# A change to a kernel

A Trainium2 kernel in raw Bass for eight cores. Each change is traced through the code before it is run; then its result is given, and at the end why.

## The inputs

From the reference program:

~~~python
D_MODEL = 1024
BATCH = 8
SEQ = 2048
DEPTH = 1
DEC_BATCH = 128
DEC_SEQ = 8
PAST_LEN = 16384
PAGE_SIZE = 128
D_A = D_MODEL
D_B = D_MODEL
K_A = 3
K_B = 31
PLE_DIM = 256
EPS = 1e-6
LN_EPS = 1e-5
SPLITS = [D_A, 2 * D_A, 3 * D_A, 4 * D_A,
          4 * D_A + D_B, 4 * D_A + 2 * D_B, 4 * D_A + 3 * D_B,
          4 * D_A + 3 * D_B + D_MODEL]
D_IN = 4 * D_A + 3 * D_B + 2 * D_MODEL
kernel_name = "hybrid_shortconv_conformer_conv_decoder_step"
def setup_inputs(seed: int = 0) -> dict:
    key = jax.random.key(seed)
    ks = jax.random.split(key, 24)
    f32 = jnp.float32
    def nrm(k, shape, scale):
        return jax.random.normal(k, shape, f32) * scale
    return {
        "x_prompt": nrm(ks[0], (BATCH, SEQ, D_MODEL), 1.0),
        "x_sample": nrm(ks[1], (DEC_BATCH, DEC_SEQ, D_MODEL), 1.0),
        "state_conv_a": nrm(ks[2], (DEPTH, DEC_BATCH, K_A - 1, D_A), 1.0),
        "state_conv_b": nrm(ks[3], (DEPTH, DEC_BATCH, K_B - 1, D_B), 0.5),
        "p_prompt": nrm(ks[4], (DEPTH, BATCH, SEQ, PLE_DIM), 1.0),
        "p_sample": nrm(ks[5], (DEPTH, DEC_BATCH, DEC_SEQ, PLE_DIM), 1.0),
        "g_mix": 1.0 + nrm(ks[6], (DEPTH, D_MODEL), 0.02),
        "w_in": nrm(ks[7], (DEPTH, D_MODEL, D_IN), D_MODEL ** -0.5),
        "w_conv_a": nrm(ks[8], (DEPTH, K_A, D_A), K_A ** -0.5),
        "w_out_a": nrm(ks[9], (DEPTH, D_A, D_MODEL), D_A ** -0.5),
        "w_conv_b": nrm(ks[10], (DEPTH, K_B, D_B), K_B ** -0.5),
        "b_conv_b": nrm(ks[11], (DEPTH, D_B), 0.02),
        "ln_g": 1.0 + nrm(ks[12], (DEPTH, D_B), 0.02),
        "ln_b": nrm(ks[13], (DEPTH, D_B), 0.02),
        "w_out_b": nrm(ks[14], (DEPTH, D_B, D_MODEL), D_B ** -0.5),
        "w_o": nrm(ks[15], (DEPTH, D_MODEL, D_MODEL), D_MODEL ** -0.5),
        "w_pe": nrm(ks[16], (DEPTH, PLE_DIM, D_MODEL), PLE_DIM ** -0.5),
        "g_ple": 1.0 + nrm(ks[17], (DEPTH, D_MODEL), 0.02),
        "w_pg": nrm(ks[18], (DEPTH, D_MODEL, D_MODEL), D_MODEL ** -0.5),
        "g_final": 1.0 + nrm(ks[19], (D_MODEL,), 0.02),
    }
~~~

## The kernel

This version passes the check below. Parts that the changes do not touch are left out, as marked.

~~~python
import contextlib
import numpy as np
import concourse.bass as bass
import concourse.mybir as mybir
from concourse.bass_utils import run_bass_kernel_spmd
F32 = mybir.dt.float32
BF16 = mybir.dt.bfloat16
AF = mybir.ActivationFunctionType
ALU = mybir.AluOpType
D = 1024
NCH = 8
EPS = 1e-6
LN_EPS = 1e-5
NTOK = 2176
NTB = 1152
V_GMIX, V_GPLE, V_BCONV, V_BCONVS, V_LNG, V_LNB = 0, 8, 16, 24, 32, 40
V_WCA = 48
V_MA, V_MB = 72, 73
NV = 74
# ... lines 20 to 23 left out
NP = 512
# ... lines 25 to 37 left out
class Sched:
# ... lines 39 to 45 left out
    def add(self, eng, fn, reads=(), writes=(), dma=None):
        idx = len(self.ops)
        chan = eng if dma is None else ("dma", dma)
        writes = list(writes)
# ... lines 50 to 77 left out
        self.ops.append(dict(eng=eng, chan=chan, fn=fn, deps=keep, dma=dma, seq=seq,
                             signal=dma is not None))
# ... lines 80 to 82 left out
    def emit(self, final_wait_eng="sp"):
# ... lines 84 to 94 left out
        with contextlib.ExitStack() as st:
# ... lines 96 to 106 left out
            def run(engname, e):
                waited = {}
                for o in ops:
# ... lines 110 to 123 left out
                    if o["signal"]:
                        ins.then_inc(sems[o["chan"]], 16 if o["dma"] is not None else 1)
# ... lines 126 to 130 left out
            def _(e):
                run("pe", e)
            @block.scalar
            def _(e):
                run("act", e)
            @block.vector
            def _(e):
                run("dve", e)
            @block.gpsimd
            def _(e):
                run("pool", e)
            @block.sync
            def _(e):
# ... lines 144 to 147 left out
    def add(self, eng, fn, reads=(), writes=(), dma=None):
        return 0
def build_program():
# ... lines 151 to 176 left out
    lnd = [nc.dram_tensor(f"lnd{i}", [2, 2 * NP * b["wb"] // b["pb"]], F32).ap() for i, b in enumerate(BLOCKS)]
    wpgd = nc.dram_tensor("wpgd", [NCH, 128, D], BF16).ap()
    vsd = nc.dram_tensor("vsd", [NCH, 2, 128, WS], BF16).ap()
    with contextlib.ExitStack() as st:
        def sb(name, shape, dt):
            return st.enter_context(nc.sbuf_tensor("t_" + name, shape, dt))
        idb = sb("idb", [128, 128], BF16)
        onesf = sb("onesf", [128, 128], F32)
        vecs = sb("vecs", [128, NV], F32)
# ... lines 186 to 188 left out
        hista = sb("hista", [128, NCH, 32], F32)
        halo_s = sb("halo_s", [128, NCH, 2], F32)
        uT = sb("uT", [128, NCH, NTB], BF16)
# ... lines 192 to 194 left out
        NRING = 14
# ... lines 196 to 202 left out
        wpg_t = regb[:, 2 * D + 2 * NTB:(NCH + 2) * D + 2 * NTB].rearrange("p (k m) -> p k m", m=D)
# ... lines 204 to 210 left out
        gmix = vta.bitcast(F32)[:, 0:D]
        vt = [t[:, :, HV:WP] for t in vtf]
        vts = [vta[:, 4 * WP + 2 * WS * i:4 * WP + 2 * WS * (i + 1)].rearrange("p (s w) -> p s w", s=2)
               for i in range(2)]
        wdif = [[vta[:, 1536 * i + 512 * q:1536 * i + 512 * q + 512] for q in range(3)] for i in range(2)]
        sexts = sb("sexts", [128, 2, 80], F32)[:]
        NXS = 4
        xsa = sb("xs", [128, NXS * D], F32)
        xs = [xsa[:, D * i:D * i + D] for i in range(NXS)]
        SEXT0 = 6 * D
        mis = sb("mis", [128, SEXT0 + 4 * (1 + NP)], BF16)
        xn, xb = [[mis[:, 2 * D * q + D * i:2 * D * q + D * i + D] for i in range(2)] for q in range(2)]
        u2Ts = [mis[:, 4 * D + D * i:4 * D + D * i + D].rearrange("p (k t) -> p k t", t=128) for i in range(2)]
# ... lines 224 to 230 stand in the diff
        msq = sb("msq", [128, 64], F32)
        rsd = sb("rsd", [128, 64], F32)
        TW = 6 * D
        tmp = sb("tmp", [128, TW], F32)
        junk = tmp.bitcast(BF16)[:, 2 * TW - D:2 * TW]
        accs = sb("accs", [128, NTB], F32)
        accq = sb("accq", [128, NTB], F32)
        tas = [reg[:, NTB * i:NTB * (i + 1)] for i in range(NTA)] + [accs, accq]
        tan = [f"ta{i}" for i in range(NTA)] + ["accs", "accq"]
        vkeeps = [sb(f"vkeep{i}", [128, 2, 64], F32)[:] for i in range(3)]
        skeep = sb("skeep", [128, NCH, 34], F32)
        ps = st.enter_context(nc.psum_tensor("ps", [128, 8, 512], F32))
        psb = ps.bitcast(BF16)
        spans = {}
        def span(nm, region, a, b):
            spans.setdefault(nm, []).append((region, a, b))
        for i in range(NTA):
            span(f"ta{i}", "reg", 4 * NTB * i, 4 * NTB * (i + 1))
        for i in range(2):
            for q in range(8):
                span(f"R{i}_{q}", f"reg", 2 * RP * i, 2 * RP * (i + 1))
                span(f"Rs{i}_{q}", f"reg", 4 * RP + 2 * RS * i, 4 * RP + 2 * RS * (i + 1))
        for k in range(NCH):
            span(f"wpg{k}", "reg", 4 * D + 4 * NTB + 2 * D * k, 4 * D + 4 * NTB + 2 * D * (k + 1))
# ... lines 255 to 259 left out
        for k in range(NCH):
# ... lines 261 to 264 left out
            for u in range(2):
                span(f"ya{k}_{u}", f"y{k}", 0, 1)
            span(f"m{k}", f"y{k}", 0, 1)
            if k == 0:
                span("fz", "y0", 0, 1)
        for b in BLOCKS:
            w = 2 * b["wb"]
            for i in range(TW // w):
                span(f"tmp{w}_{i}", "tmp", w * i, w * i + w)
        for i, nm in enumerate(("A0", "A1", "B0", "B1")):
            for k in (2 * i, 2 * i + 1):
                span(nm, f"c{k}", 0, 2048)
        for i in range(2):
            span(f"xn{i}", "mis", 2 * D * i, 2 * D * i + 2 * D)
            span(f"xb{i}", "mis", 4 * D + 2 * D * i, 4 * D + 2 * D * i + 2 * D)
            span(f"u2T{i}", "mis", 8 * D + 2 * D * i, 8 * D + 2 * D * i + 2 * D)
            for h in range(2):
                span(f"xbh{i}{h}", "mis", 4 * D + 2 * D * i + D * h, 4 * D + 2 * D * i + D * h + D)
                span(f"u2h{i}{h}", "mis", 8 * D + 2 * D * i + D * h, 8 * D + 2 * D * i + D * h + D)
        for nm in ("sexth", "sext_0", "sext_1"):
            span(nm, "mis", 2 * SEXT0, 2 * SEXT0 + 8 * (1 + NP))
        for i, b in enumerate(BLOCKS):
            h = NP * b["wb"] // b["pb"]
            for q in range(3):
# ... lines 289 to 295 stand in the diff
            hw = NP * b["wb"] // b["pb"]
            for i in range((NXS * D - XT0) // hw):
                span(f"xt{hw}_{i}", "xsr", 4 * (XT0 + hw * i), 4 * (XT0 + hw * (i + 1)))
            if f"tmp{hw}_0" not in spans:
                for i in range(TW // hw):
                    span(f"tmp{hw}_{i}", "tmp", hw * i, hw * i + hw)
        span("junk", "tmp", TW - D // 2, TW)
        for i in range(2):
            for nm in (f"vt{i}_0", f"vt{i}_1", f"vt{i}z"):
                span(nm, "vt", 0, 8 * WP)
            for nm in (f"vts{i}h", f"vts{i}_0", f"vts{i}_1"):
                span(nm, "vt", 8 * WP + 4 * WS * i, 8 * WP + 4 * WS * (i + 1))
            for q in range(3):
                span(f"wd{i}{q}", "vt", 3072 * i + 1024 * q, 3072 * i + 1024 * q + 1024)
        span("gmix", "vt", 0, 4 * D)
        def meet(a, b):
            return any(r == q and a0 < b1 and b0 < a1 for r, a0, a1 in spans[a] for q, b0, b1 in spans[b])
        def kind(a):
            return a.split("_")[0] if a[:3] == "tmp" else a[:3].rstrip("0123456789_")
        for i in range(2):
            for h in range(2):
                span(f"Ah{i}{h}", f"c{2 * i + h}", 0, 2048)
                span(f"Bh{i}{h}", f"c{4 + 2 * i + h}", 0, 2048)
        alias = {a: [b for b in spans if kind(a) != kind(b) and meet(a, b)] for a in spans}
        def go(S, plan):
# ... lines 321 to 323 left out
            def palloc():
                p = pairs[pair_ctr[0] % len(pairs)]
                pair_ctr[0] += 1
                return 2 * p
            def pres(b):
                return [f"ps{b}", f"ps{b + 1}"]
            tmp_st = dict(k=0, w=0)
            def talloc():
                w = tmp_st["w"]
                k = tmp_st["k"] % (TW // w)
                tmp_st["k"] += 1
                return tmp[:, w * k:w * k + w], f"tmp{w}_{k}"
            BORDER = [7, 0, 1, 2, 3, 4, 5, 6]
            WL = plan or []
# ... lines 338 to 343 left out
            def pump(maxn=4):
                n = 0
                while n < maxn and wst["nl"] < len(WL) and wst["nl"] - NRING < wst["nd"]:
# ... lines 347 to 350 left out
                    src = wsrc(WL[t])
                    S.add("pool", lambda e, k=k, src=src: e.dma_start(out=ring[k][:, :], in_=src),
                          writes=[f"ring{k}"], dma=f"ring{k}")
            def wuse(nm, j, c0=0):
                t = len(used)
                used.append((nm, c0, j))
                if plan:
                    assert WL[t] == (nm, c0, j)
                    if t >= wst["nl"]:
                        pump(NRING)
                    assert t < wst["nl"] and t - NRING < wst["nd"]
                return t
# ... lines 363 to 377 left out
            def rms_stats(src_ap, src_res, half=False, sink=None):
                sap, sres = sink or (junk, "junk")
# ... lines 380 to 395 left out
            def sample_hist(j):
                S.add("pool", lambda e: e.dma_start(
                    out=vts[j % 2][:, :, 0:240], in_=sb_d[128 * j:128 * j + 128, :, :]),
                    writes=[f"vts{j % 2}h"], dma=f"vts{j % 2}")
# ... lines 400 to 458 left out
            def fill(nf):
# ... lines 460 to 462 left out
            def last_weights(nm, ks):
                t, src = {"wo": (wo_t, w_o), "wpe": (wpe_t, w_pe)}[nm]
# ... lines 465 to 520 left out
            def do_block(bi, blk):
                wb, pb = blk["wb"], blk["pb"]
                sw = wb - pb
                nb = NP // pb
                U = nb
# ... lines 526 to 531 left out
                nt = len(tiles)
# ... lines 533 to 541 left out
                def u_res(k, c0):
                    return [f"uT{t}" for t in range(c0 // 128, (c0 + wb + 127) // 128)]
                def pp(b):
                    return ps[:, b:b + 2, 0:wb]
                def rng(t, u):
                    return t[:, uw * u:uw * u + uw]
                def two(t):
                    return t[:, 0:uw].rearrange("p (s n) -> p s n", s=2)
                def proj(k_, u, src=None, res=None):
                    b = palloc()
                    mm8(b, k_, uT if src is None else src, u_res if res is None else res, u)
                    return b
                def pcols(a):
                    return a[:, :, 0:pb]
                def scols(a):
                    return a[:, :, pb:wb]
                def pph(a, u):
                    return a if U == 1 else a[:, u, :].rearrange("p (s n) -> p s n", s=2)
                def use_pairs(*p):
                    pairs[:] = p
                    pair_ctr[0] = 0
                pend_taps, pend_sums, pend_fin = [], [], []
                def flush(work):
                    while work:
                        work.pop(0)()
                def s2_proj(j):
                    kv, kg = wcol(4, j), wcol(5, j)
                    for u in range(U):
                        s2_unit(j, u, kv, kg)
                        if u == U - 1:
                            wdone(2)
                        if pend_taps:
                            pend_taps.pop(0)()
                    s2_out(j)
                def s2_unit(j, u, kv, kg):
# ... lines 577 to 587 stand in the diff
                        reads=pres(bv) + [tgr], writes=[f"vt{v}_{u}"])
                    if sw:
                        S.add("dve", lambda e, bv=bv, tg=tg, u=u: e.scalar_tensor_tensor(
                            out=vts[v][:, u, 240:304].rearrange("p (s n) -> p s n", s=2), in0=scols(two(tg)), scalar=1.0,
                            in1=scols(pp(bv)), op0=ALU.add, op1=ALU.mult),
                            reads=pres(bv) + [tgr], writes=[f"vts{v}_{u}"])
                        S.add("dve", lambda e, bv=bv, tg=tg, u=u: e.scalar_tensor_tensor(
                            out=vkeep[:, u, :].rearrange("p (s n) -> p s n", s=2), in0=scols(two(tg)), scalar=1.0,
                            in1=scols(pp(bv)), op0=ALU.add, op1=ALU.mult),
                            reads=pres(bv) + [tgr], writes=[f"{vn}{u}"])
                    if last:
                        S.add("dve", lambda e, bv=bv, tg=tg: e.scalar_tensor_tensor(
                            out=vkeep[:, :, 0:15], in0=two(tg)[:, :, NP - 15:NP], scalar=1.0,
                            in1=pp(bv)[:, :, NP - 15:NP], op0=ALU.add, op1=ALU.mult),
                            reads=pres(bv) + [tgr], writes=[f"{vn}{u}"])
                def s2_out(j):
                    v, vkeep, vn = j % 2, vkeeps[j % 3], f"vkeep{j % 3}_"
                    vres = [f"vt{v}_{u}" for u in range(U)]
                    kres = [f"{vn}{u}" for u in range(U)]
                    h0 = HV if bi else 0
                    S.add("sp", lambda e: e.dma_start(out=vd[bi][j, :, :, h0:].rearrange("s p w -> p s w"),
# ... lines 609 to 641 left out
                def s2_conv(j):
                    for _ in s2_conv_g(j):
                        pass
# ... lines 645 to 717 left out
                def ln_stats():
# ... lines 719 to 727 left out
                    tm, tv, ts = lt[0][:, 0:w], lt[0][:, w:2 * w], lt[0][:, 2 * w:4 * w]
                    tmr, tvr, tsr = lt[1][0] + "m", lt[1][0], lt[1][1]
# ... lines 730 to 754 left out
                def s3_chunk(j):
                    flush(pend_taps)
                    S.add("pool", lambda e: e.tensor_copy(out=sext[:, :, 0:1], in_=halo_s[:, j, :].unsqueeze(2)),
                          reads=[f"halo_s{j}"], writes=["sexth"])
                    if sw:
                        S.add("pool", lambda e: e.tensor_copy(
                            out=sexts[:, :, 0:16], in_=hista[:, j, :].rearrange("p (s w) -> p s w", s=2)),
                            reads=["hista"], writes=["sextsh"])
                    kh, kc = wcol(2, j), wcol(1, j)
                    for u in range(U):
                        s3_s(u, proj(kh, u), proj(kc, u))
                        if pend_sums:
                            pend_sums.pop(0)()
                    wdone(2)
                    if U == 1 and pend_sums:
                        pend_sums.pop(0)()
                    ts = [s3_taps(j, u) for u in range(U)] if j == NCH - 1 else None
                    kz, kb = wcol(3, j), wcol(0, j)
                    zs = [s3_z(u, proj(kz, u), proj(kb, u)) for u in range(U)]
                    wdone(2)
                    for u in range(U):
                        if ts is None:
                            pend_taps.append(lambda u=u: s3_gate(j, u, s3_taps(j, u), zs[u]))
                        else:
                            s3_gate(j, u, ts[u], zs[u])
# ... lines 780 to 789 stand in the diff
                    t, r = t0 or talloc()
                    t2 = two(t)
                    parts = [("", "h", pcols, sext[:, :, 0:NP], sext[:, :, 1:1 + NP])]
                    if sw:
                        parts.append(("s", "sh", scols, sexts[:, :, 0:64], sexts[:, :, 16:80]))
                    for (q, qh, cols, prev, cur) in parts:
                        rres = [f"sext{q}_{i}" for i in range(U)] + [f"sext{qh}", "vecs"]
                        o, rq = cols(t2), r + q
                        if t0 is None:
                            S.add("dve", lambda e, o=o, prev=prev: e.tensor_scalar(
                                out=o, in0=pph(prev, u), scalar1=wt[0], scalar2=None, op0=ALU.mult),
                                reads=rres, writes=[rq])
                        for p in ((0, 1) if U == 1 else (u,)):
                            src = prev[:, 1, :] if p == 0 else cur[:, 0, :]
                            if U == 1:
                                oo = o[:, p, :]
                            else:
                                oo, src = o, src.rearrange("p (s n) -> p s n", s=2)
                            S.add("dve", lambda e, oo=oo, src=src: e.scalar_tensor_tensor(
                                out=oo, in0=src, scalar=wt[1], in1=oo, op0=ALU.mult, op1=ALU.add),
                                reads=rres + [rq], writes=[rq])
                        S.add("dve", lambda e, o=o, cur=cur: e.scalar_tensor_tensor(
                            out=o, in0=pph(cur, u), scalar=wt[2], in1=o, op0=ALU.mult, op1=ALU.add),
                            reads=rres + [rq], writes=[rq])
                    return t2, r
                def s3_gate(j, u, t, z):
                    t2, r = t
                    S.add("dve", lambda e: e.tensor_tensor(
                        out=yaT[:, j, uw * u:uw * u + uw].rearrange("p (s n) -> p s n", s=2), in0=t2,
                        in1=two(z[0]), op=ALU.mult),
                        reads=[r, r + "s", z[1]], writes=[f"ya{j}_{u}", r, r + "s"])
                def s3_keep(j):
                    sres = [f"sext_{u}" for u in range(U)]
# ... lines 823 to 832 left out
                def s3_s(u, bh, bc):
                    th, thr = talloc()
                    S.add("act", lambda e: e.activation(out=two(th), in_=pp(bh), func=AF.Copy),
                          reads=pres(bh), writes=[thr])
                    S.add("dve", lambda e: e.tensor_tensor(out=pph(sext[:, :, 1:1 + NP], u), in0=pcols(pp(bc)),
                                                           in1=pcols(two(th)), op=ALU.mult),
                          reads=pres(bc) + [thr], writes=[f"sext_{u}"])
                    if sw:
                        S.add("dve", lambda e: e.tensor_tensor(out=pph(sexts[:, :, 16:80], u), in0=scols(pp(bc)),
                                                               in1=scols(two(th)), op=ALU.mult),
                              reads=pres(bc) + [thr], writes=[f"sexts_{u}"])
                def s3_z(u, bz, bb):
                    tz, tzr = talloc()
                    S.add("act", lambda e: e.activation(out=two(tz), in_=pp(bz), func=AF.Silu),
                          reads=pres(bz), writes=[tzr])
                    S.add("dve", lambda e: e.tensor_tensor(out=two(tz), in0=pp(bb), in1=two(tz), op=ALU.mult),
                          reads=pres(bb) + [tzr], writes=[tzr])
                    return tz, tzr
                hf = n
                own = [(tmp[:, hf * i:hf * i + 2 * hf], [f"tmp{hf}_{i}", f"tmp{hf}_{i + 1}"], 0)
                       for i in range(0, TW // hf - 1, 2)]
                ext = [(xsa[:, XT0 + hf * i:XT0 + hf * i + 2 * hf], [f"xt{hf}_{i}", f"xt{hf}_{i + 1}"], 1)
                       for i in range(0, (NXS * D - XT0) // hf - 1, 2)]
                pool = ext + own
                pst = dict(ext=True)
                def tget(stay=None):
                    ok = [i for i, t in enumerate(pool) if not (stay and t[2])]
                    return pool.pop(([i for i in ok if pool[i][2] == (stay is False)] or ok)[0])
                def tput(t):
                    if pst["ext"] or not t[2]:
                        pool.append(t)
                def tu(t, u):
                    return t[0][:, uw * u:uw * u + uw], t[1][u:u + 1] if U == 2 else t[1]
                def th(t, h, s):
# ... lines 867 to 880 stand in the diff
                    ca, cb = c0 if type(c0) is tuple else (c0, c0)
                    ta, tb = wuse("in", ja, ca), wuse("in", jb, cb)
                    ka, kb = ta % NRING, tb % NRING
                    i = gbuf[0] % 2
                    gbuf[0] += 1
                    d = (wdifx if ca != cb else wdif)[i]
                    ra, rb, rd = f"ring{ka}", f"ring{kb}", [f"w{'x' if ca != cb else 'd'}{i}{q}" for q in range(3)]
                    A, B = ring[ka], ring[kb]
                    for o, a, b, rs, w in ((d[0], B[:, 0:512], A[:, 0:512], [ra, rb], rd[0]),
                                           (d[1], B[:, 512:D], d[0], [rb, rd[0]], rd[1]),
                                           (B[:, 0:512], B[:, 512:D], B[:, 0:512], [rb], rb),
                                           (d[2], A[:, 512:D], d[1], [ra, rd[1]], rd[2])):
                        S.add("dve", lambda e, o=o, a=a, b=b: e.tensor_tensor(out=o, in0=a, in1=b, op=ALU.subtract),
                              reads=rs, writes=[w])
                    gw[c0, ja] = (ta, tb, ka, kb, d, rd)
                def ures(lo, hi):
                    return [f"uT{t}" for t in range(lo // 128, (hi + 127) // 128)]
                def g_pair(c0, ja, jb, evac, fill, mid):
                    ga, gb = tget(c0 == 8 or ja == 7), tget(c0 == 8 or jb == 7)
                    g_core((c0, ja), lambda s: th(gb, 1, s),
                           lambda w, h, s, src, sres: evac(*th((ga, gb)[w], h, s), src, sres), fill, mid)
                    return ga, gb
                def g_core(key, last_, evac, fill, mid, order=(1, 0)):
                    ta, tb, ka, kb, d, rd = gw.pop(key)
                    A, B, ra, rb = ring[ka], ring[kb], [f"ring{ka}"], [f"ring{kb}"]
                    X, C, Y = 0, 1, 2
                    def pt(b):
                        return ps[:, b, 0:wb]
                    def sub(s):
                        r1 = ures(wb * s, wb * s + wb)
                        r2 = ures(hf + wb * s, hf + wb * s + wb)
                        def prod(b, w, wr, src, sr, first):
                            for k in range(4):
                                S.add("pe", lambda e, k=k: e.matmul(
                                    pt(b), lhsT=w[:, 128 * k:128 * k + 128], rhs=src(k), start=first and k == 0,
                                    stop=k == 3, skip_group_check=True), reads=wr + sr, writes=[f"ps{b}"])
# ... lines 917 to 923 stand in the diff
                        v22, r22 = last_(s)
                        def plus(out, w):
                            S.add("dve", lambda e: e.tensor_tensor(out=out, in0=pt(X), in1=v22, op=ALU.add),
# ... lines 927 to 945 stand in the diff
                        for w in order:
                            evac(w, 1, s, *((v22, []) if w else (pt(C), [f"ps{C}"])))
                        fill()
                    for s in range(U):
                        sub(s)
# ... lines 951 to 1000 stand in the diff
                          reads=sres + ores, writes=ores)
                def halves(t_, src, res, u, b):
                    k_ = t_ % NRING
                    for si in range(2):
                        c0 = uw * u + wb * si
                        for q in range(2):
                            for k in range(4 * q, 4 * q + 4):
                                S.add("pe", lambda e, k=k, si=si, c0=c0: e.matmul(
                                    ps[:, b + si, 0:wb], lhsT=ring[k_][:, 128 * k:128 * k + 128],
                                    rhs=src[:, k, c0:c0 + wb], start=(k == 0), stop=(k == NCH - 1)),
                                    reads=[f"ring{k_}"] + res(k, c0), writes=[f"ps{b + si}"])
                            if (si, q) != (1, 1):
                                yield
                held = {}
                zs = [(j, u) for j in range(NCH) for u in range(U)]
                def cres(j, u):
                    return [f"c{j}_{u}"] if U == 2 else [f"c{j}_0", f"c{j}_1"]
# ... lines 1018 to 1025 left out
                def z_silu(i):
                    if i < len(zs):
                        j, u = zs[i]
                        c, r = rng(cbuf[:, j], u), cres(j, u)
                        S.add("act", lambda e: e.activation(out=c, in_=c, func=AF.Silu,
                                                            scale=vcol(V_LNG, j), bias=vcol(V_LNB, j)),
                              reads=r + ["vecs"], writes=r)
                def z_part(j, u):
# ... lines 1034 to 1036 left out
                    t_ = held["z", j]
# ... lines 1038 to 1060 left out
                tg, tah = {}, {}
                def gate_plain(j):
                    t_ = wuse("in", j, 7)
# ... lines 1064 to 1072 left out
                def gate_gen(j):
                    t_ = wuse("in", j, 7)
                    g = tget(False)
                    b = palloc()
                    yield from halves(t_, uT, u_res, 0, b)
                    o, r = tu(g, 0)
                    S.add("act", lambda e: e.activation(out=two(o), in_=pp(b), func=AF.Tanh, scale=0.5),
                          reads=pres(b), writes=r)
                    wfree(t_)
                    tg["a", j] = g
                def o_part(br, j, u):
                    src, sres = (yaT, "ya") if br == "a" else (cbufb, "yb")
# ... lines 1085 to 1089 left out
                    t_, g = held[br, j], tg[br, j]
# ... lines 1091 to 1150 left out
                def gates(br, c0, ja, jb, *parts, mids=()):
# ... lines 1152 to 1156 left out
                    def mid(end):
                        for _ in range(len(todo) if end else 1):
                            if todo:
                                todo.pop(0)()
# ... lines 1161 to 1201 left out
                def s6_B(ti):
                    sl = ti % 2
                    b = palloc()
                    for h in range(2):
# ... lines 1206 to 1210 left out
                        src = psb[:, b + h, 0:512].rearrange("p (k t) -> p k t", t=128)
# ... lines 1212 to 1217 left out
                def s6_C(ti, split=False):
                    sl = ti % 2
                    be, bg = palloc(), palloc()
                    if ti < nt - 1:
                        be, bg = bg, be
# ... lines 1223 to 1238 left out
                    if split:
                        for h in range(2):
                            S.add("act", lambda e, h=h: e.activation(out=B2[:, h], in_=ps[:, bg + h, :], func=AF.Tanh,
                                                                     scale=rs2_ap),
# ... lines 1243 to 1273 left out
                def s6_last(ti):
# ... lines 1275 to 1279 left out
                    for h in range(2):
                        rb = f"Bh{sl}{h}"
# ... lines 1282 to 1313 left out
                if bi == 0:
# ... lines 1315 to 1364 left out
                    s2_ev(1, 0, 4, 6)
# ... lines 1366 to 1369 left out
                    pump(NRING)
                    sample_hist(0)
                    sample_hist(1)
                    mm(3, 0)
                    wdone(2)
                    s2_ev(0, 1, 0, 2)
                    s2_out(0)
                    mm(3, 1)
                    wdone(2)
                    s2_ev(1, 1, 4, 6)
                    s2_out(1)
                    pair_ctr[0] = 0
                else:
                    use_pairs(3, 0, 1, 2)
                    s2_proj(0)
                    us_make(0)
                    us_make(1)
                    s2_proj(1)
# ... lines 1388 to 1409 stand in the diff
                else:
                    flush(pend_sums)
                    s2_conv(6)
                    c = pair_ctr[0]
                    lru = [pairs[(c + i) % 4] for i in range(4)]
                use_pairs(*lru)
                if not bi:
                    gate_plain(0)
                flush(pend_sums)
                gate_plain(1)
                if not bi:
                    us_make(2)
                g_weights(7, 2, 3)
                use_pairs(*(lru[0:2] if U == 2 else lru[2:3]))
                s2_conv(7)
                pgk = []
                def pg():
                    for _ in range(2):
                        if pgk:
                            pg_mul(pgk.pop(0))
                if not bi:
                    pg_tile(pool.pop([i for i, t in enumerate(pool) if not t[2]][-1]))
# ... lines 1432 to 1543 left out
        S = Sched(nc)
# ... lines 1545 to 1548 left out
def kernel(x_prompt, x_sample, state_conv_a, state_conv_b, p_prompt, p_sample,
# ... lines 1550 to 1556 left out
    vecs = np.zeros((128, NV), np.float32)
# ... lines 1558 to 1593 left out
    cols = np.arange(9 * D)
# ... lines 1595 to 1635 left out
~~~

## The check

Each version is built for the chip and then run in the instruction-level simulator with its race detector on. The run must end, and the outputs must be finite and agree with the reference within bounds. A version can fail by a data race, a semaphore race, a deadlock, NaN or inf, wrong values, a read of memory that it has not written, or a refusal by the build. The simulator fills memory that was never written with NaN and refuses most reads of bytes that still belong to an earlier tile. The race detector takes semaphore waits and drains, with what follows from them, as order. Queue order serves between TensorE's matmuls and transposes, except in the row-tile case below; on another engine it does not order a compute instruction's write after an earlier compute instruction's read, whatever the distance. It also counts as data races, when nothing orders them, two engines on one PSUM bank and 32-partition quadrant, reads included; two matmuls from different row tiles of one tiling mode into one bank and quadrant; and two Pool instructions in which different Q7 cores both read or both write the same 16 partitions, the cores being counted from each operand's start partition. A wait on an engine's compute instruction covers its earlier compute instructions. Most reads of SBUF or PSUM bytes last written under another tensor's name are refused, padding included.

## Change 1, to the kernel above

~~~diff
--- before.py
+++ after.py
@@ -224,7 +224,7 @@
         sext = mis.bitcast(F32)[:, SEXT0 // 2:SEXT0 // 2 + 2 * (1 + NP)].rearrange("p (s w) -> p s w", s=2)
         HMAX = NTB // 2
         XT0 = 2 * HMAX
-        wdifx = [[xsa.bitcast(BF16)[:, 4 * HMAX + 1536 * i + 512 * q:4 * HMAX + 1536 * i + 512 * q + 512]
+        wdifx = [[xsa.bitcast(BF16)[:, 8 * HMAX + 1536 * i + 512 * q:8 * HMAX + 1536 * i + 512 * q + 512]
                   for q in range(3)] for i in range(2)]
         pgo = [t[:, 12 * HMAX:12 * HMAX + D] for t in (xsa.bitcast(BF16), mis)]
         ssq = sb("ssq", [128, 64], F32)
@@ -289,7 +289,8 @@
                 span(f"us{i}{q}", "mis", 8 * h * q, 8 * h * (q + 1))
             span(f"us{i}3", "xsr", 0, 8 * h)
             for q in range(3):
-                span(f"wx{i}{q}", "xsr", 8 * HMAX + 3072 * i + 1024 * q, 8 * HMAX + 3072 * i + 1024 * (q + 1))
+                span(f"wx{i}{q}", "xsr", 16 * HMAX + 3072 * i + 1024 * q, 16 * HMAX + 3072 * i + 1024 * (q + 1))
+        span("ux2", "xsr", 8 * HMAX, 16 * HMAX)
         for i in range(NXS):
             span(f"xs{i}", "xsr", 4 * D * i, 4 * D * (i + 1))
         for b in BLOCKS:
@@ -577,11 +578,12 @@
                     bv = proj(kv, u)
                     bg = proj(kg, u)
                     s2_ev(j, u, bv, bg)
-                def s2_ev(j, u, bv, bg):
+                def s2_ev(j, u, bv, bg, t=None):
                     v, vkeep, vn = j % 2, vkeeps[j % 3], f"vkeep{j % 3}_"
-                    tg, tgr = talloc()
-                    S.add("act", lambda e, bg=bg, tg=tg: e.activation(out=two(tg), in_=pp(bg), func=AF.Tanh, scale=0.5),
-                          reads=pres(bg), writes=[tgr])
+                    tg, tgr = t or talloc()
+                    if t is None:
+                        S.add("act", lambda e, bg=bg, tg=tg: e.activation(out=two(tg), in_=pp(bg), func=AF.Tanh, scale=0.5),
+                              reads=pres(bg), writes=[tgr])
                     S.add("dve", lambda e, bv=bv, tg=tg, u=u: e.scalar_tensor_tensor(
                         out=pph(vt[v], u), in0=pcols(two(tg)), scalar=1.0, in1=pcols(pp(bv)),
                         op0=ALU.add, op1=ALU.mult),
@@ -780,10 +782,11 @@
                     pend_taps.append(lambda: s3_keep(j))
                 def s3_tap0(j, u):
                     t, r = talloc()
-                    S.add("act", lambda e: e.activation(
-                        out=two(t), in_=pph(sext[:, :, 0:NP], u), func=AF.Copy,
-                        scale=vecs[:, V_WCA + 3 * j:V_WCA + 3 * j + 1]),
-                        reads=[f"sext_{i}" for i in range(U)] + ["sexth", "vecs"], writes=[r])
+                    for q, cols, prev in [("", pcols, sext[:, :, 0:NP])] + ([("s", scols, sexts[:, :, 0:64])] if sw else []):
+                        S.add("act", lambda e, cols=cols, prev=prev: e.activation(
+                            out=cols(two(t)), in_=pph(prev, u), func=AF.Copy,
+                            scale=vecs[:, V_WCA + 3 * j:V_WCA + 3 * j + 1]),
+                            reads=[f"sext{q}_{i}" for i in range(U)] + [f"sext{q}h", "vecs"], writes=[r + q])
                     return t, r
                 def s3_taps(j, u, t0=None):
                     wt = [vecs[:, V_WCA + 3 * j + k:V_WCA + 3 * j + k + 1] for k in range(3)]
@@ -867,14 +870,20 @@
                     return t[0][:, hf * h + wb * s:hf * h + wb * s + wb], t[1][h:h + 1]
                 us = [(mis if q < 3 else xsa.bitcast(BF16))[:, 4 * hf * (q % 3):4 * hf * (q % 3 + 1)].rearrange(
                     "p (k t) -> p k t", k=4) for q in range(4)]
+                usr = [f"us{bi}{q}" for q in range(4)]
+                us2 = us[2]
+                def us_far():
+                    us[2], usr[2] = xsa.bitcast(BF16)[:, 4 * HMAX:8 * HMAX].rearrange("p (k t) -> p k t", k=4), "ux2"
+                def us_near():
+                    us[2], usr[2] = us2, f"us{bi}2"
                 def us_make(q):
                     a11, a12 = uT[:, 0:4, 0:hf], uT[:, 4:8, 0:hf]
                     a21, a22 = uT[:, 0:4, hf:N], uT[:, 4:8, hf:N]
                     o, a, b, op = [(us[0], a21, a22, ALU.add), (us[1], us[0], a11, ALU.subtract),
                                    (us[2], a12, us[1], ALU.subtract), (us[3], a11, a21, ALU.subtract)][q]
                     S.add("dve", lambda e: e.tensor_tensor(out=o, in0=a, in1=b, op=op),
-                          reads=[f"uT{t}" for t in range(nt)] + ([f"us{bi}{q - 1}"] if q in (1, 2) else []),
-                          writes=[f"us{bi}{q}"])
+                          reads=[f"uT{t}" for t in range(nt)] + ([usr[q - 1]] if q in (1, 2) else []),
+                          writes=[usr[q]])
                 gw = {}
                 gbuf = [0]
                 def g_weights(c0, ja, jb):
@@ -917,7 +926,8 @@
                         def ut(k0, c0_):
                             return lambda k: uT[:, k0 + k, c0_:c0_ + wb]
                         def su(q):
-                            return lambda k: us[q][:, k, wb * s:wb * s + wb]
+                            t = us[q]
+                            return lambda k: t[:, k, wb * s:wb * s + wb]
                         def copy(out, b, w):
                             S.add("act", lambda e: e.activation(out=out, in_=pt(b), func=AF.Copy),
                                   reads=[f"ps{b}"], writes=w)
@@ -927,19 +937,19 @@
                                   reads=[f"ps{X}", "gx"] + r22, writes=w)
                         prod(X, A[:, 0:512], ra, ut(0, wb * s), r1, True)
                         copy(pt(C), X, [f"ps{C}"])
-                        prod(Y, d[0], [rd[0]], su(0), [f"us{bi}0"], True)
+                        prod(Y, d[0], [rd[0]], su(0), [usr[0]], True)
                         copy(v22, Y, r22)
                         fill()
-                        prod(X, d[1], [rd[1]], su(1), [f"us{bi}1"], False)
+                        prod(X, d[1], [rd[1]], su(1), [usr[1]], False)
                         plus(pt(Y), [f"ps{Y}"])
                         prod(C, A[:, 512:D], ra, ut(4, wb * s), r1, False)
                         evac(0, 0, s, pt(C), [f"ps{C}"])
                         fill()
-                        prod(X, B[:, 0:512], rb, su(3), [f"us{bi}3"], False)
+                        prod(X, B[:, 0:512], rb, su(3), [usr[3]], False)
                         copy(pt(C), X, [f"ps{C}", "gx"])
                         plus(v22, r22)
                         mid(s == U - 1)
-                        prod(Y, B[:, 512:D], rb, su(2), [f"us{bi}2"], False)
+                        prod(Y, B[:, 512:D], rb, su(2), [usr[2]], False)
                         evac(1, 0, s, pt(Y), [f"ps{Y}"])
                         fill()
                         prod(C, d[2], [rd[2]], ut(4, hf + wb * s), r2, False)
@@ -951,50 +961,75 @@
                     wfree(ta)
                     wfree(tb)
                 held2 = {}
-                def value(j):
-                    t_ = wuse("in", j, 4)
-                    held2[j] = palloc()
-                    yield from halves(t_, uT, u_res, 0, held2[j])
+                def gate2(j):
+                    t_ = wuse("in", j, 5)
+                    for u in range(U):
+                        b = palloc()
+                        yield from halves(t_, uT, u_res, u, b)
+                        t, r = talloc()
+                        S.add("act", lambda e, b=b, t=t: e.activation(out=two(t), in_=pp(b), func=AF.Tanh, scale=0.5),
+                              reads=pres(b), writes=[r])
+                        held2[j, u] = t, r
+                        yield
                     wfree(t_)
                 def s2_late(j):
-                    t_ = wuse("in", j, 5)
-                    bg = proj(t_ % NRING, 0)
+                    use_pairs(*((2, 3) if j == NCH - 1 else (0, 1)) if U == 2 else (0, ))
+                    t_ = wuse("in", j, 4)
+                    for u in range(U):
+                        s2_ev(j, u, proj(t_ % NRING, u), None, held2[j, u])
                     wfree(t_)
-                    s2_ev(j, 0, held2[j], bg)
                     s2_out(j)
                 def s3_pair(j, filler):
                     flush(pend_taps)
-                    flush(pend_sums)
+                    if U == 1:
+                        flush(pend_sums)
                     g_weights((3, 0), j, j)
                     S.add("pool", lambda e: e.tensor_copy(out=sext[:, :, 0:1], in_=halo_s[:, j, :].unsqueeze(2)),
                           reads=[f"halo_s{j}"], writes=["sexth"])
-                    use_pairs(1 if j > 1 else 0, 3)
+                    if sw:
+                        S.add("pool", lambda e: e.tensor_copy(
+                            out=sexts[:, :, 0:16], in_=hista[:, j, :].rearrange("p (s w) -> p s w", s=2)),
+                            reads=["hista"], writes=["sextsh"])
+                    use_pairs(*((2, 0, 1, 3) if U == 2 else (1 if j > 1 else 0, 3)))
                     th_, tc_ = wuse("in", j, 2), wuse("in", j, 1)
-                    s3_s(0, proj(th_ % NRING, 0), proj(tc_ % NRING, 0))
+                    for u in range(U):
+                        s3_s(u, proj(th_ % NRING, u), proj(tc_ % NRING, u))
+                        if pend_sums:
+                            pend_sums.pop(0)()
                     wfree(th_)
                     wfree(tc_)
-                    (tz, tzr), (tv, tvr) = talloc(), talloc()
-                    use_pairs(2)
+                    tzs = [talloc() for u in range(U)]
+                    tv, tvr = talloc()
+                    use_pairs(*((2, 3) if U == 2 else (2, )))
                     taps = []
+                    nf = [0]
                     def fill():
-                        if not taps:
-                            taps.append(s3_tap0(j, 0))
+                        if nf[0] % 4 == (1 if U == 2 else 0):
+                            taps.append(s3_tap0(j, nf[0] // 4))
+                        nf[0] += 1
                         next(filler, None)
+                    def piece(h, s):
+                        if U == 2:
+                            return tzs[h][0][:, wb * s:wb * s + wb], tzs[h][1]
+                        return tzs[0][0][:, n * h:n * h + n], tzs[0][1]
                     def evac(w, h, s, src, sres):
-                        a = tz[:, n * h:n * h + n]
+                        a, r = piece(h, s)
                         if w == 0:
-                            S.add("act", lambda e: e.activation(out=a, in_=src, func=AF.Silu), reads=sres, writes=[tzr])
+                            S.add("act", lambda e: e.activation(out=a, in_=src, func=AF.Silu), reads=sres, writes=[r])
                         else:
                             S.add("dve", lambda e: e.tensor_tensor(out=a, in0=src, in1=a, op=ALU.mult),
-                                  reads=(sres or [tvr]) + [tzr], writes=[tzr])
-                    def mid(end):
-                        taps[0] = s3_taps(j, 0, taps[0])
-                    g_core(((3, 0), j), lambda s: (tv[:, 0:n], [tvr]), evac, fill, mid, (0, 1))
+                                  reads=(sres or [tvr]) + [r], writes=[r])
+                            if h == 0:
+                                u = len(taps) - 1
+                                taps[u] = s3_taps(j, u, taps[u])
+                    g_core(((3, 0), j), lambda s: (tv[:, wb * s:wb * s + wb] if U == 2 else tv[:, 0:n], [tvr]),
+                           evac, fill, lambda end: None, (0, 1))
                     for _ in filler:
                         pass
-                    s3_gate(j, 0, taps[0], (tz, tzr))
+                    for u in range(U):
+                        s3_gate(j, u, taps[u], tzs[u])
                     s3_keep(j)
-                    use_pairs(3)
+                    use_pairs(*((0, 1) if j == NCH - 2 else (2, 3)) if U == 2 else (3, ))
                     s2_conv(j - 1)
                 def ev_gate(o, ores, src, sres):
                     S.add("act", lambda e: e.activation(out=o, in_=src, func=AF.Tanh, scale=0.5),
@@ -1388,22 +1423,30 @@
                     us_make(2)
                     us_make(3)
                 s3_chunk(0)
-                if sw:
+                if bi:
+                    s3_pair(1, gate2(2))
+                else:
                     sample_hist(2)
-                s3_pair(1, value(2)) if bi else s3_chunk(1)
-                for j in range(2, NCH):
-                    if bi:
-                        use_pairs(0)
-                        s2_late(j)
-                        s3_pair(j, value(j + 1) if j < NCH - 1 else gate_gen(0))
-                        continue
-                    s2_conv(j - 2)
-                    s2_proj(j)
-                    s3_chunk(j)
+                    us_far()
+                    us_make(0)
+                    s3_chunk(1)
+                    us_make(1)
+                    s2_conv(0)
+                    us_make(3)
+                    s2_proj(2)
+                    us_make(2)
+                    s3_pair(2, gate2(3))
+                    sample_hist(3)
+                for j in range(2 if bi else 3, NCH if bi else NCH - 1):
+                    s2_late(j)
+                    s3_pair(j, gate2(j + 1) if j < NCH - 1 else gate_gen(0))
                     if sw and j + 1 < NCH:
                         sample_hist(j + 1)
-                    if j < 5:
-                        us_make((0, 1, 3)[j - 2])
+                if not bi:
+                    s2_late(7)
+                    use_pairs(0, 1, 2, 3)
+                    s3_chunk(7)
+                    us_near()
                 flush(pend_taps)
                 if bi:
                     lru = [0, 2, 1, 3]
~~~

### Trace

**Step 1, hunks.**
- `wdifx` moves to bf16 column `8 * HMAX` of `xsa`. The `wx` spans move too, and `ux2` is new.
- `s2_ev` can take a finished tanh tile.
- `s3_tap0` gains a sample part.
- `us_far`/`us_near` switch `us[2]`; names go through `usr`; `su` captures its tile.
- `value` becomes `gate2` (tanh into a `tmp` slot). `s2_late` does the value projection.
- `s3_pair` handles U == 2, with samples, new pairs and fill counts.
- The first block's loop uses `s3_pair` for chunks 2 to 6.

**Step 2, shapes.** HMAX = 576. The spans, `NTB`, `NTOK` and the 240:304 sample slice fit wb = 288, pb = 256, U = 2, hf = 576 for block 0. Block 1 fits wb = 512, U = 1, hf = 512, sw = 0. The `BLOCKS` line is left out, so these values are inferred.

**Step 3, bytes in `xsa` (16384 per partition).** `us[3]` takes 0..4608. Far `us[2]` is bf16 2304..4608, bytes 4608..9216, equal to `span("ux2", "xsr", 8 * HMAX, 16 * HMAX)`. `wdifx` starts at bf16 4608, byte 9216, and ends at 9216 + 6144 = 15360, inside the tensor. Its span starts at 16 * 576 = 9216 and agrees.
The `pgo` tile at bf16 6912 covers bytes 13824..15872 and now meets `wx1`. `pg_tile` is called after `s2_conv(7)`, when `wx` is dead. The `pgo` span is among left-out lines, so its ordering cannot be read.

**Step 4, does `ux2` get dependencies?** `kind("ux2")` is "ux"; xs, xt and wx have other kinds, so `alias` links every overlap. It is disjoint from `us03`. Its first write is `us_make(2)`, before `s3_pair(2, ...)` reads it.

**Step 5, why far, and is `us[1]` intact later?** Near `us[2]` in block 0 is mis columns 4608..6912, and sext begins at 6144. A near write during the chunks would destroy sext, but `us_far()` precedes all of them. `us[0]` and `us[1]` end at 4608 and stay clear of sext. Calls run 0, 1, 3, 2, so `us_make(2)` finds `us[1]`. After `us_near()`, `flush(pend_taps)` ends sext's use, and the existing `us_make(2)` rebuilds near from `us[1]`. In block 1 near ends at 8 * 512 + 2048 = 6144, so there is no overlap. `us_make` unpacks `o, a, b` at call time and `su` stores `t`, so a deferred lambda does not see the switch.

**Step 6, fill counts.** `sub` calls `fill` four times. At U = 2, nf runs 0..7: tap0 is made at nf = 1 for u = 0 and at nf = 5 for u = 1. `evac(1, 0, s, pt(Y))` comes after the second fill of each sub, so `len(taps) - 1` is 0, then 1. At U = 1 tap0 comes at nf = 0 only. Each tap is therefore finished once.
`gate2` yields 3 + 1 per unit: 8 for U = 2, 4 for U = 1; the drain loop then runs `wfree`.

**Step 7, output pieces.** Column = 576 * h + 288 * s, and unit u owns columns 576 * u. `piece(h, s)` returns `tzs[h]` at wb * s, which matches `two(z[0])` in `s3_gate`. Silu (w = 0) comes before the multiply in both halves; the second half uses order (0, 1). `tv` at wb * s matches `last_`.

**Step 8, PSUM.** `g_core` owns banks 0, 1, 2. Block 0: th u0 banks 4,5; tc u0 0,1; th u1 2,3; tc u1 6,7 if `pend_sums` allocates none. The filler then uses pairs 2 and 3, banks 4..7. No result is kept in PSUM across phases, and `ps` names order reuse.
Bank C = 1 needs care: ScalarE writes it and a matmul with start False adds. The Trainium skill's PSUM page says engine writes do not set `has_written`, so an earlier matmul must have. In block 0, tc u0 wrote banks 0 and 1 for 288 columns with start at k = 0. In block 1, `s2_late` projects into pair 0 for 512 columns, and for j = 1 th uses pair 0. Sub 1 of block 0 keeps the bits, since nothing clears bank 1. The body of `pend_sums` is left out.

**Step 9, tmp slots.** Block 0 has 6144 // 576 = 10. Apart from the pending sums and the conv, a pair takes th 2, tz 2, tv 1, tap 2, gate 2 = 9. tz u0 must survive tz u1, tv, tap 2, gate 2: six later tallocs, below 10. The first gate tile must survive tap u1, gate u1 and the tallocs of `s2_conv`; earlier code held z tiles across the same conv plus four tallocs. Block 1 has 6 slots: tz sees tv, tap, gate; the gate tile sees only conv's allocations, whose count is left out. `s2_late` calls no talloc.

**Step 10, sample taps.** `pph(sexts[:, :, 0:64], u)` is [128, 2, 32], as is `cols(two(t))`. Reads are `sexts_0`, `sexts_1`, `sextsh`; all are written before, by `s3_s` and the new Pool copy. Does the write of `r + "s"` alone miss the slot's previous owner, recorded under `r`? The preceding ACT instruction writes `r`, so its waits stand ahead in the same queue and cover the second. The DVE taps read `rq`, and `s3_gate` writes both names, so the next owner is ordered.

**Step 11, history and convolution order.** `sample_hist(2)` precedes `s2_proj(2)`; `sample_hist(3)` comes after pair 2 and before `s2_late(3)`; the loop j = 3..6 gives 4..7. Each follows `s2_out` of the same-parity chunk. Convs: 0 explicit, pairs 2..6 give 1..5, then 6 and 7. Block 1's pairs 1..7 give 0..6. conv(j - 1) precedes ev(j + 1).

**Step 12, `gbuf` parity.** Block 0 now makes five calls, so `g_weights(7, 2, 3)` takes `wdif[1]`, vt bytes 3072..6144, reaching vts. `s2_out(7)` is already issued and aliases order its reads. Whether `s2_conv(7)` reads vts itself is in left-out lines; the `vsd` tensor and Rs tiles suggest a DRAM route.

**Step 13, ring, sums and leftovers.** A pair holds at most five ring slots of 14. `wdone(2)` in `s3_chunk(7)` comes with every earlier weight freed. Pairs number four before `lru` is computed. In block 0 `s3_pair` pops two pending sums, as `s3_chunk` does. `gate_gen(0)` in block 1 takes an ext tile at bytes 4608..8704, which `wx` no longer touches.

**Step 14, weighing.** No printed line fails. The remaining risks are left-out spans and slot counts, and slightly more bf16 rounding. The riskiest access is far `us[2]`, closed by `span("ux2", ...)` and by the order of `us_make`. The forecast is a pass.

Verdict before the run: it passes the check (chance of passing: 77 in 100).

### Result

The version passed the check.

## Why change 1 passed

A near version read memory that it had not written, or went out of bounds:

~~~text
RuntimeError: Attempt to read data for sbuf tensor t_mis (id: 35) accessed memory that's uninitialized
~~~

From that version to this one (the hunks that bear on the fault; 5 others are left out):

~~~diff
--- before.py
+++ after.py
@@ -927,5 +927,6 @@
                             return lambda k: uT[:, k0 + k, c0_:c0_ + wb]
                         def su(q):
-                            return lambda k: us[q][:, k, wb * s:wb * s + wb]
+                            t = us[q]
+                            return lambda k: t[:, k, wb * s:wb * s + wb]
                         def copy(out, b, w):
                             S.add("act", lambda e: e.activation(out=out, in_=pt(b), func=AF.Copy),
~~~

The easiest place to break is the choice of address for `us[2]`. `us_far()` points it into `xsa`, and `us_near()` points it back into `mis` before the program is emitted. `S.add` stores a lambda in `fn`, and `rhs=src(k)` runs only when that lambda runs, likely in `run` at emission.

`t = us[q]` takes the tile when `su(q)` is called, that is, while the instruction is recorded. `us_make` does the same by unpacking `o, a, b, op`. Write, read and the name `ux2` then all mean bf16 columns 2304 to 4608 of `xsa` (bytes 4608 to 9216).

In the near version `lambda k: us[q][:, k, wb * s:wb * s + wb]` looks the list up after `us_near()`. The block 0 matmuls of `s3_pair` then read `mis` columns 4608 to 6912, while `usr[2]` had already given the dependency name `ux2`. Those columns cover part of `u2Ts`, which ends at 6144, and part of `sext`. The message names `t_mis` and uninitialized data, which fits. The instruction is not named, so the exact read is likely.

The deciding rule is Python's late binding, from the code. The refusal of unwritten memory comes from the check. On a chip the near version would multiply unrelated bytes and give wrong numbers (not run).

The trace in hindsight. The forecast was right, and step 5 decided it: "`su` stores `t`, so a deferred lambda does not see the switch".

Step 5 has one false clause: "`us_far()` precedes all of them", said of the chunks. In block 0 `s3_chunk(0)` comes before `us_far()`. What holds is that `us_far()` precedes every printed block 0 `us_make` up to `us_near()`.

Step 14 credits `span("ux2", ...)` and the order of `us_make`. The near version has that span too and still failed, so the capture had to be named.

Steps 2, 3, 8, 9 and 12 rested on left-out lines: `BLOCKS`, the `pgo` span, the `pend_sums` body, the conv's slot use, and `WP` with the conv's reads. The pass settles these doubts for the simulator only.

To carry over. When a change makes a table entry such as `us[2]` switch buffers during recording, check for each deferred lambda whether it takes the tile when recorded or when emitted, and that its dependency name is taken at the same moment.
